# A change to a kernel

A Trainium2 kernel in Tile. Each change is traced through the code before it is run; then its result is given, and at the end why.

## The inputs

From the reference program:

~~~python
D_MODEL = 1024
BATCH = 1
SEQ = 512
DEPTH = 1
LN_EPS = 1e-5
RMS_EPS = 1e-6
GLA_HEADS = 4
GLA_DK = D_MODEL // 2
GLA_DV = D_MODEL
GLA_HK = GLA_DK // GLA_HEADS
GLA_HV = GLA_DV // GLA_HEADS
GLA_GATE_RANK = 16
GLA_TAU = 16.0
GLA_CHUNK = 64
MLA_HEADS = 8
MLA_Q_RANK = 384
MLA_KV_RANK = 256
MLA_NOPE = 128
MLA_ROPE = 64
MLA_V = 128
MLA_QK = MLA_NOPE + MLA_ROPE
ROPE_THETA = 10000.0
Q_BLOCK = 128
D_FF = 4 * D_MODEL
N_BRANCH = 2
DEEPNORM_ALPHA = (2.0 * DEPTH) ** 0.25
DEEPNORM_BETA = (8.0 * DEPTH) ** -0.25
IN_SPLITS = (GLA_DK, GLA_DK, GLA_DV, GLA_DV, GLA_GATE_RANK, MLA_Q_RANK, MLA_KV_RANK + MLA_ROPE, N_BRANCH * D_MODEL)
D_IN = sum(IN_SPLITS)
kernel_name = 'hybrid_gla_mla_deepnorm_block'
~~~

The reference program's inputs, by name, type and shape:

~~~text
x: float32 [1, 512, 1024]
positions: int32 [1, 512]
ln_in_g: float32 [1024]
ln_in_b: float32 [1024]
w_in: float32 [1, 1024, 5840]
w_gla_a2: float32 [1, 16, 512]
b_gla_a2: float32 [1, 512]
gla_norm_g: float32 [1, 1024]
w_o_gla: float32 [1, 1024, 1024]
q_a_norm_g: float32 [1, 384]
w_q_b: float32 [1, 384, 1536]
kv_a_norm_g: float32 [1, 256]
w_kv_b: float32 [1, 256, 2048]
w_o_mla: float32 [1, 1024, 1024]
b_gate: float32 [1, 2048]
w_out: float32 [1, 1024, 1024]
ln1_g: float32 [1, 1024]
ln1_b: float32 [1, 1024]
w_ff1: float32 [1, 1024, 4096]
w_ff2: float32 [1, 4096, 1024]
ln2_g: float32 [1, 1024]
ln2_b: float32 [1, 1024]
~~~

## The kernel

This version passes the check below.

~~~python
import math
from contextlib import ExitStack
import numpy as np
import concourse.bass as bass
import concourse.tile as tile
from concourse import mybir
from concourse._compat import with_exitstack
F32 = mybir.dt.float32
F32R = mybir.dt.float32r
BF = mybir.dt.bfloat16
I32 = mybir.dt.int32
U8 = mybir.dt.uint8
AF = mybir.ActivationFunctionType
ALU = mybir.AluOpType
AX = mybir.AxisListType
P = 128
T = 512
D = 1024
NT = T // P
NK = D // P
LN_EPS = 1e-5
RMS_EPS = 1e-6
GH = 4
HV = 256
MH = 8
QR = 384
KVR = 256
NOPE = 128
ROPE = 64
HQ = NOPE + ROPE
DFF = 4 * D
ALPHA = 2.0 ** 0.25
C_Q, C_K, C_V, C_R, C_A, C_G = 0, 512, 1024, 2048, 3072, 3792
LAT = 720
LQ = 16
LKV = 400
LKR = 656
MAGIC = 12582912.0
TWO_PI_1 = 6.28125
TWO_PI_2 = 0.0019350051879882812
TWO_PI_3 = 2.0 * math.pi - TWO_PI_1 - TWO_PI_2
PI_F = float(np.nextafter(np.float32(math.pi), np.float32(0.0)))
LEVELS = (1, 2, 4, 8, 16, 32, 64)
PACK_A = P + 2 * NK
PACK_B = 3 + 2 + NK + GH + 2 * NK + 2 * NK + P + 32
@with_exitstack
def tile_hybrid_block(ctx: ExitStack, tc: tile.TileContext, I, out, dbg=None):
    nc = tc.nc
    dbg = dbg or {}
    consts = ctx.enter_context(tc.tile_pool(name="consts", bufs=1))
    wp = ctx.enter_context(tc.tile_pool(name="wp", bufs=3))
    pa = ctx.enter_context(tc.tile_pool(name="pa", bufs=32))
    pb = ctx.enter_context(tc.tile_pool(name="pb", bufs=22))
    sm = ctx.enter_context(tc.tile_pool(name="sm", bufs=4))
    pm = ctx.enter_context(tc.tile_pool(name="pm", bufs=4, space=bass.MemoryType.PSUM))
    px = ctx.enter_context(tc.tile_pool(name="px", bufs=4, space=bass.MemoryType.PSUM))
    uid = [0]
    def nm(s):
        uid[0] += 1
        return f"{s}_{uid[0]}"
    def A(shape, dt=F32, n="a"):
        return pa.tile(shape, dt, tag="A", name=nm(n))
    def B(shape, dt=F32, n="b"):
        return pb.tile(shape, dt, tag="B", name=nm(n))
    def S(shape, dt=F32, n="s"):
        return sm.tile(shape, dt, tag=n, name=nm(n))
    def MM(n="mm"):
        return pm.tile([P, T], F32, tag="mm", name=nm(n))
    def PX(shape=(P, T), dt=F32, n="px"):
        return px.tile(list(shape), dt, tag="px", name=nm(n))
    def f(ap):
        return ap.bitcast(F32)
    act = nc.scalar.activation
    vtt = nc.vector.tensor_tensor
    vts = nc.vector.tensor_scalar
    stt = nc.vector.scalar_tensor_tensor
    gtt = nc.gpsimd.tensor_tensor
    mm = nc.tensor.matmul
    def bcast_row(name):
        t = A([P, D], F32, "bc")
        src = I[name]
        nc.scalar.dma_start(t, bass.AP(tensor=src.tensor, offset=src.offset, ap=[[0, P], [1, D]]))
        return t
    def split(src, hi, lo, scale=None):
        if scale is None:
            act(hi, src, AF.Copy)
            vtt(lo, src, f(hi), op=ALU.subtract)
        else:
            act(hi, src, AF.Copy, scale=scale)
            stt(lo, src, scale, f(hi), op0=ALU.mult, op1=ALU.subtract)
    ca = consts.tile([P, PACK_A], F32, name="ca")
    nc.scalar.dma_start(ca, I["c_pack_a"])
    xt = []
    def load_x(*tts):
        for tt in tts:
            t = A([P, D], F32, "x")
            for c in (slice(0, T), slice(T, D)) if tt == 0 else (slice(0, D),):
                nc.sync.dma_start(t[:, c], I["x"][tt * P:(tt + 1) * P, c])
            xt.append(t)
    load_x(0, 1)
    ident = ca[:, 0:P]
    g_in = ca[:, P:P + NK]
    b_in = ca[:, P + NK:P + 2 * NK]
    mhalf = consts.tile([P, 8], F32, name="mhalf")
    nc.vector.memset(mhalf, -0.5)
    identr = consts.tile([P, P], F32R, name="identr")
    identb = consts.tile([P, P], BF, name="identb")
    negb = consts.tile([P, P], BF, name="negb")
    stream = []
    st = {"dma": 0, "spl": 0}
    DMA_AHEAD, SPLIT_AHEAD = 2, 1
    def plan(name, c0, n, k_lo=0, k_hi=None, heads=None, res=False):
        w = I[name]
        K = w.shape[0] // P
        k_hi = K if k_hi is None else k_hi
        idx = []
        for k0 in range(k_lo, k_hi, 2):
            nk = min(2, k_hi - k0)
            if heads is None:
                src = w.rearrange("(k p) n -> p k n", p=P)
                dmas = [(slice(0, nk), src[:, k0:k0 + nk, c0:c0 + n], None)]
            else:
                hw, h0, nh = heads
                src = w.rearrange("(k p) (h c) -> p k h c", p=P, c=hw)
                cw = n // nh
                dmas = [(kk, src[:, k0 + kk, h0:h0 + nh, c0:c0 + cw], cw) for kk in range(nk)]
            idx.append(len(stream))
            stream.append({"dmas": dmas, "nk": nk, "n": n, "res": res})
        return {"idx": idx, "nk": k_hi - k_lo}
    def pump(i):
        while st["dma"] < min(len(stream), i + 1 + DMA_AHEAD):
            e = stream[st["dma"]]
            raw = wp.tile([P, 2, T], F32, tag="wraw", name=nm("wraw"))
            for sl, src, cw in e["dmas"]:
                dst = raw[:, sl, :e["n"]]
                if cw is not None:
                    dst = dst.rearrange("p (h c) -> p h c", c=cw)
                nc.sync.dma_start(dst, src)
            e["raw"] = raw
            st["dma"] += 1
        while st["spl"] < min(len(stream), i + 2 + SPLIT_AHEAD):
            e = stream[st["spl"]]
            if st["spl"] > i + SPLIT_AHEAD and not e["res"]:
                break
            nk, n = e["nk"], e["n"]
            if e["res"]:
                hi, lo = A([P, 2, T], F32R, "whr"), A([P, 2, T], F32R, "wlr")
            else:
                hi = wp.tile([P, 2, T], F32R, tag="whi", bufs=2, name=nm("whi"))
                lo = wp.tile([P, 2, T], F32R, tag="wlo", bufs=2, name=nm("wlo"))
            raw = e.pop("raw")
            st["ins"] = act(hi[:, :nk, :n], raw[:, :nk, :n], AF.Copy)
            vtt(lo[:, :nk, :n], raw[:, :nk, :n], f(hi[:, :nk, :n]), op=ALU.subtract)
            e["w"] = (hi, lo)
            st["spl"] += 1
    def weights(pl, k):
        i = pl["idx"][k // 2]
        pump(i)
        hi, lo = stream[i]["w"]
        return hi[:, k % 2, :], lo[:, k % 2, :]
    active = []
    def spawn(g):
        active.append(g)
        return g
    def step(g):
        try:
            next(g)
        except StopIteration:
            active.remove(g)
    WID = [2]
    def tick(width):
        for g in list(active[:width or WID[0]]):
            step(g)
    def finish(*gs):
        while any(g in active for g in gs):
            for g in list(active):
                if g in gs:
                    step(g)
    def gemm_fm(pl, xs, n, evac, width=None, toks=slice(0, T), accs=None):
        na = n // P
        accs = accs or [MM() for _ in range(na)]
        for k in range(pl["nk"]):
            hi, lo = weights(pl, k)
            xh, xl = xs[k][:, 0, toks], xs[k][:, 1, toks]
            first, last = k == 0, k == pl["nk"] - 1
            for a in range(na):
                c = slice(a * P, (a + 1) * P)
                o = accs[a][:, toks]
                mm(o, hi[:, c], xh, start=first, stop=False)
                mm(o, hi[:, c], xl, start=False, stop=False)
                mm(o, lo[:, c], xh, start=False, stop=last)
            if not last:
                tick(width)
        if evac is not None:
            for a in range(na):
                evac(a, accs[a])
                if a == na // 2 - 1:
                    pump(pl["idx"][-1] + 1)
        tick(width)
        return accs
    def gemm_tm(pls, xs, n, evac, width=None, tts=range(NT), guard=None):
        accs = {}
        share = n <= 256 and len(pls) == 1 and len(tts) == NT
        nk = pls[0]["nk"]
        for k in range(nk):
            ws = [weights(pl, k) for pl in pls]
            first, last = k == 0, k == nk - 1
            for tt in tts:
                c = slice(tt * P, (tt + 1) * P)
                xh, xl = xs[k][:, 0, c], xs[k][:, 1, c]
                for j, (hi, lo) in enumerate(ws):
                    if first:
                        if share and tt % 2:
                            accs[tt, j] = accs[tt - 1, j][:, 256:]
                        else:
                            accs[tt, j] = MM()
                    o = accs[tt, j][:, :n]
                    opens = first and not (share and tt % 2)
                    mm(o, xh, hi[:, :n], start=opens, stop=False, skip_group_check=share)
                    mm(o, xh, lo[:, :n], start=False, stop=False, skip_group_check=share)
                    mm(o, xl, hi[:, :n], start=False, stop=last, skip_group_check=share)
            if not last:
                tick(width)
        if guard:
            guard()
        todo = [(tt, j) for tt in tts for j in range(len(pls))]
        for i, (tt, j) in enumerate(todo):
            evac(tt, j, accs[tt, j])
            if i == len(todo) // 2 - 1:
                pump(pls[-1]["idx"][-1] + 1)
        tick(width)
    half = LAT // 2
    PL = {}
    for i in range(2):
        PL["lat", i] = plan("w_in", C_A + i * half, half, res=True)
    PL["q"] = plan("w_in", C_Q, T)
    PL["k"] = plan("w_in", C_K, T)
    for hp in range(2):
        PL["v", hp] = plan("w_in", C_V + hp * T, T)
        PL["r", hp] = plan("w_in", C_R + hp * T, T)
    def plan_qr(g):
        PL["qr", g] = plan("w_q_b", NOPE, 4 * ROPE, heads=(HQ, 4 * g, 4))
    for br in range(2):
        for mb in range(2):
            PL["g", br, mb] = plan("w_in", C_G + br * D + mb * T, T)
        plan_qr(br)
    def plan_pair(pr):
        PL["qn", pr] = plan("w_q_b", 0, 2 * P, heads=(HQ, 2 * pr, 2))
        PL["kn", pr] = plan("w_kv_b", 0, 2 * P, heads=(2 * P, 2 * pr, 2))
        PL["mv", pr] = plan("w_kv_b", P, 2 * P, heads=(2 * P, 2 * pr, 2))
    PL["yg", 0] = plan("w_o_gla", 0, T)
    plan_pair(0)
    PL["yg", 1] = plan("w_o_gla", T, T)
    plan_pair(1)
    plan_pair(2)
    plan_pair(3)
    for mb in range(2):
        PL["ym", mb] = plan("w_o_mla", mb * T, T)
    def plan_zip(key, specs):
        pls = [{"idx": [], "nk": 8} for _ in specs]
        for k0 in range(0, 8, 2):
            for j, (name, c0, kb, res) in enumerate(specs):
                pls[j]["idx"] += plan(name, c0, T, kb + k0, kb + k0 + 2, res=res)["idx"]
        PL[key] = pls
    plan_zip("out", [("w_out", 0, 0, True), ("w_out", T, 0, True)])
    FC = (12, 12, 8)
    fb = 0
    for ci, nb in enumerate(FC):
        for b in range(nb // 4):
            PL["f1", ci, b] = plan("w_ff1", (fb + 4 * b) * P, T, res=(ci == 0 and b == 0))
        if ci < 2:
            for nh in range(2):
                PL["f2", ci, nh] = plan("w_ff2", nh * T, T, fb, fb + nb)
        else:
            plan_zip("f2last", [("w_ff2", 0, fb, True), ("w_ff2", T, fb, True)])
        fb += nb
    def ln_rows(src, dst, mv, on_act=False):
        bst = S([P, 2, 6], F32, "bst")
        for j in range(2):
            nc.vector.bn_stats(bst[:, j, :], src[:, j * T:(j + 1) * T])
        nc.vector.bn_aggr(mv, bst)
        vts(mv[:, 1:2], mv[:, 1:2], LN_EPS, None, op0=ALU.add)
        gtt(mv[:, 1:2], mv[:, 1:2], mhalf[:, 0:1], op=ALU.pow)
        if on_act:
            nmr = S([P, 1], F32, "nmr")
            stt(nmr, mv[:, 0:1], -1.0, mv[:, 1:2], op0=ALU.mult, op1=ALU.mult)
            act(dst, src, AF.Identity, scale=mv[:, 1:2], bias=nmr)
        else:
            vts(dst, src, mv[:, 0:1], mv[:, 1:2], op0=ALU.subtract, op1=ALU.mult)
    def ln_transpose(rows, g, b, outs, hf, alt=False):
        tk = slice(hf * 256, (hf + 1) * 256)
        for k in range(NK):
            if len(outs) <= k:
                outs.append(A([P, 2, T], F32R, "hT"))
            p = MM() if alt and k in (4, 5) else PX()
            for i in range(2):
                nc.tensor.transpose(p[:, i * P:(i + 1) * P], rows[2 * hf + i][:, k * P:(k + 1) * P], ident)
            tmp = B([P, 256], F32, "lnt")
            act(outs[k][:, 0, tk], p[:, :256], AF.Identity, scale=g[:, k:k + 1], bias=b[:, k:k + 1])
            if alt and k % 2:
                act(tmp, p[:, :256], AF.Identity, scale=g[:, k:k + 1], bias=b[:, k:k + 1])
            else:
                vts(tmp, p[:, :256], g[:, k:k + 1], b[:, k:k + 1], op0=ALU.mult, op1=ALU.add)
            yield vtt(outs[k][:, 1, tk], tmp, f(outs[k][:, 0, tk]), op=ALU.subtract)
    mvin = consts.tile([P, NT, 2], F32, name="mvin")
    hT = []
    def ln_in0():
        for tt in range(2):
            ln_rows(xt[tt], xt[tt], mvin[:, tt, :], on_act=tt == 0)
        yield from ln_transpose(xt, g_in, b_in, hT, 0, alt=True)
    pump(-1)
    last_in = list(ln_in0())[6]
    act(identr, ident, AF.Copy)
    act(identb, ident, AF.Copy)
    cb = consts.tile([P, PACK_B], F32, name="cb")
    nc.scalar.dma_start(cb, I["c_pack_b"])
    cut = np.cumsum([0, 3, 2, NK, GH, 2 * NK, NK, NK, P, 32]).tolist()
    qag, kvg, glg, bga, bgt, ln1g, ln1b, neg, invf = [cb[:, cut[i]:cut[i + 1]] for i in range(9)]
    posi = consts.tile([P, NT], I32, name="posi")
    nc.scalar.dma_start(posi, I["positions"].rearrange("(t p) -> p t", p=P))
    lmask = consts.tile([P, len(LEVELS), 64], U8, name="lmask")
    lmi = B([P, len(LEVELS), 64], I32, "lmi")
    nc.scalar.dma_start(lmi, I["c_lmask"])
    wa2 = B([80, T], F32, "wa2")
    nc.gpsimd.memset(wa2, 0.0)
    for i in range(3):
        nc.scalar.dma_start(wa2[32 * i:32 * i + 16, :], I["w_gla_a2"])
    hbg = consts.tile([P, 2 * NK], F32, name="hbg")
    cs2 = consts.tile([P, NT, ROPE], F32, name="cs2")
    sn2 = consts.tile([P, NT, ROPE], F32, name="sn2")
    def prep():
        with tc.issue_after(last_in.ins):
            vts(hbg, bgt, 0.5, None, op0=ALU.mult)
            nc.vector.tensor_copy(negb, neg)
            nc.vector.tensor_copy(lmask, lmi)
        posf = consts.tile([P, NT], F32, name="posf")
        with tc.issue_after(last_in.ins):
            nc.vector.tensor_copy(posf, posi)
        ang = B([P, NT, 32], F32, "ang")
        for tt in range(NT):
            vts(ang[:, tt, :], invf, posf[:, tt:tt + 1], None, op0=ALU.mult)
        yield
        angs = []
        for sh in (0.0, 0.25):
            kq = B([P, NT, 32], F32, "kq")
            vts(kq, ang, 1.0 / (2.0 * math.pi), sh, op0=ALU.mult, op1=ALU.add)
            vts(kq, kq, MAGIC, None, op0=ALU.add)
            vts(kq, kq, MAGIC, None, op0=ALU.subtract)
            r = B([P, NT, 32], F32, "rr")
            stt(r, kq, -TWO_PI_1, ang, op0=ALU.mult, op1=ALU.add)
            stt(r, kq, -TWO_PI_2, r, op0=ALU.mult, op1=ALU.add)
            stt(r, kq, -TWO_PI_3, r, op0=ALU.mult, op1=ALU.add)
            vts(r, r, sh * 2.0 * math.pi, PI_F, op0=ALU.add, op1=ALU.min)
            vts(r, r, -PI_F, None, op0=ALU.max)
            angs.append(r)
            yield
        act(sn2[:, :, 32:], angs[0], AF.Sin)
        act(cs2[:, :, :32], angs[1], AF.Sin)
        nc.vector.tensor_copy(cs2[:, :, 32:], cs2[:, :, :32])
        vts(sn2[:, :, :32], sn2[:, :, 32:], -1.0, None, op0=ALU.mult)
        yield
    def rope(src, cs, sn, dst, tmp, tmp2):
        vtt(tmp, src, cs, op=ALU.mult)
        vtt(tmp2[..., 0:32], src[..., 32:64], sn[..., 0:32], op=ALU.mult)
        vtt(tmp2[..., 32:64], src[..., 0:32], sn[..., 32:64], op=ALU.mult)
        gtt(dst, tmp, tmp2, op=ALU.add)
    lat = [None] * NT
    def ev_lat(i):
        def e(a, j, ps):
            if lat[a] is None:
                lat[a] = A([P, LAT], F32, "lat")
            if (a + i) % 2 == 0:
                nc.vector.tensor_copy(lat[a][:, i * half:(i + 1) * half], ps[:, :half])
            else:
                act(lat[a][:, i * half:(i + 1) * half], ps[:, :half], AF.Copy)
        return e
    QK = [None] * GH
    def ev_q(a, ps):
        QK[a] = A([P, 2, T], F32, "qk")
        act(QK[a][:, 1, :], ps, AF.Copy, scale=P ** -0.5)
    def ev_k(a, ps):
        nc.vector.tensor_copy(QK[a][:, 0, :], ps)
    qlT, ckT, GL, KKs = [], [], [], []
    aT = B([80, T], F32R, "aT")
    wa = B([80, T], F32R, "wa")
    def rms_T(c0, n, g, outs):
        ss = S([P, NT], F32, "ss")
        for tt in range(NT):
            j = B([P, T], F32, "sqj")
            with tc.issue_after(st["ins"].ins):
                act(j[:, :n], lat[tt][:, c0:c0 + n], AF.Square, accum_out=ss[:, tt:tt + 1])
        vts(ss, ss, 1.0 / n, RMS_EPS, op0=ALU.mult, op1=ALU.add)
        rs = S([P, NT], F32, "rs")
        gtt(rs, ss, mhalf[:, :NT], op=ALU.pow)
        yield
        for tt in range(NT):
            vts(lat[tt][:, c0:c0 + n], lat[tt][:, c0:c0 + n], rs[:, tt:tt + 1], None, op0=ALU.mult)
        yield
        for k in range(n // P):
            p = PX()
            for tt in range(NT):
                nc.tensor.transpose(p[:, tt * P:(tt + 1) * P], lat[tt][:, c0 + k * P:c0 + (k + 1) * P], ident)
            yield
            o = A([P, 2, T], F32R, "latT")
            split(p, o[:, 0, :], o[:, 1, :], scale=g[:, k:k + 1])
            outs.append(o)
    t_ln = [None]
    def latents():
        p = PX()
        for tt in range(NT):
            nc.tensor.transpose(p[:16, tt * P:(tt + 1) * P], lat[tt][:, 0:16], ident)
        act(wa, wa2, AF.Copy)
        vtt(wa[64:80], wa2[64:80], f(wa[64:80]), op=ALU.subtract)
        act(aT, wa2, AF.Copy, scale=0.0)
        yield
        for i in (0, 2):
            act(aT[32 * i:32 * i + 16], p[:16, :], AF.Copy)
        at = B([16, T], F32, "at")
        vtt(at, p[:16, :], f(aT[0:16]), op=ALU.subtract)
        nc.vector.tensor_copy(aT[32:48], at)
        yield
        azs = []
        for h in range(GH):
            z = PX()
            mm(z, wa[:, h * P:(h + 1) * P], aT, start=True, stop=True)
            az = B([P, T], F32, "az")
            last = act(az, z, AF.Abs, bias=bga[:, h:h + 1])
            g = B([P, T], F32, "g")
            vts(g, z, bga[:, h:h + 1], 0.0, op0=ALU.add, op1=ALU.min)
            azs.append(az)
            GL.append(g)
            if h % 2 == 1:
                yield
        with tc.issue_after(last.ins):
            for h in range(GH):
                last = act(azs[h], azs[h], AF.Exp, scale=-1.0)
        yield
        with tc.issue_after(last.ins):
            for h in range(GH):
                last = act(azs[h], azs[h], AF.Ln, bias=1.0)
        t_ln[0] = last
        for h in range(GH):
            gtt(GL[h], GL[h], azs[h], op=ALU.subtract)
        yield
    def latents2():
        yield from rms_T(LQ, QR, qag, qlT)
        yield from rms_T(LKV, KVR, kvg, ckT)
        kr = B([P, NT, ROPE], F32, "kr")
        kt1 = B([P, NT, ROPE], F32, "kt1")
        kt2 = B([P, NT, ROPE], F32, "kt2")
        for tt in range(NT):
            rope(lat[tt][:, LKR:LKR + ROPE], cs2[:, tt, :], sn2[:, tt, :], kr[:, tt, :], kt1[:, tt, :], kt2[:, tt, :])
        yield
        krh = B([P, NT, 2, ROPE], F32R, "krh")
        krl = B([P, NT, ROPE], F32R, "krl")
        for i in range(2):
            act(krh[:, :, i, :], kr, AF.Copy)
        vtt(krl, kr, f(krh[:, :, 0, :]), op=ALU.subtract)
        yield
        KK = A([P, 2, T], F32R, "KK")
        p = PX(dt=F32R)
        for tt in range(NT):
            nc.tensor.transpose(p[:, tt * P:(tt + 1) * P], krh[:, tt].rearrange("p a b -> p (a b)"), identr)
        act(KK[:, 0, :], f(p), AF.Copy)
        p = PX(dt=F32R)
        for tt in range(NT):
            nc.tensor.transpose(p[:ROPE, tt * P:(tt + 1) * P], krl[:, tt, :], identr)
        yield
        act(KK[:ROPE, 1, :], f(p[:ROPE]), AF.Copy)
        KKs.append(KK)
    def lr(t2, s):
        v = t2[:, 0, :]
        return bass.AP(tensor=v.tensor, offset=v.offset, ap=[v.ap[0], [2 * s, T // (2 * s)], [T + s, 2], [1, s]])
    def pairs(v, s):
        return v.rearrange("p (n two s) -> p n two s", two=2, s=s)
    Vh = [None] * GH
    Rg = [None] * GH
    ogT = [None] * NK
    def proj_v(hp, guard=None):
        hs = (2 * hp, 2 * hp + 1)
        def e(a, j, ps):
            for i, h in enumerate(hs):
                if Vh[h] is None:
                    Vh[h] = (A([P, NT, HV], F32R, "vh"), A([P, NT, HV], F32R, "vl"))
                split(ps[:, i * HV:(i + 1) * HV], Vh[h][0][:, a, :], Vh[h][1][:, a, :])
        gemm_tm([PL["v", hp]], hT, T, e, guard=guard)
    def proj_r(hp):
        hs = (2 * hp, 2 * hp + 1)
        def e(a, j, ps):
            th = B([P, T], F32, "th")
            act(th, ps, AF.Tanh, scale=0.5)
            for i, h in enumerate(hs):
                if Rg[h] is None:
                    Rg[h] = A([P, NT, HV], F32, "rg")
                stt(Rg[h][:, a, :], th[:, i * HV:(i + 1) * HV], 1.0, ps[:, i * HV:(i + 1) * HV],
                    op0=ALU.add, op1=ALU.mult)
        gemm_tm([PL["r", hp]], hT, T, e)
    SS = [None] * GH
    def gla_levels(h):
        qk = QK[h]
        QK[h] = None
        rp = A([P, 2, T], F32, "rp")
        nc.vector.tensor_copy(rp[:, 1, :], GL[h])
        nc.gpsimd.memset(rp[:, 0, :], 0.0)
        SD = B([P, NT, P], F32, "SD")
        p = PX()
        for tt in range(NT):
            c = slice(tt * P, (tt + 1) * P)
            mm(p[:, c], qk[:, 0, c], qk[:, 1, c], start=True, stop=True)
        yield
        vtt(SD, p.rearrange("p (t i) -> p t i", i=P), ident[:, None, :].to_broadcast([P, NT, P]), op=ALU.mult)
        SDf = SD.rearrange("p t i -> p (t i)")
        s128 = s256 = None
        def vec(s):
            E = B([P, T], F32, "E")
            act(pairs(E, s), lr(rp, s), AF.Exp, scale=1.0 / 16.0)
            M = B([P, T], F32, "M")
            vtt(pairs(M, s), pairs(E, s), lr(qk, s), op=ALU.mult)
            if s < 256:
                Rv, Pv = pairs(rp[:, 0, :], s), pairs(rp[:, 1, :], s)
                n = T // (2 * s)
                gtt(Rv[:, :, 0, :], Rv[:, :, 0, :], Pv[:, :, 1, s - 1:s].to_broadcast([P, n, s]), op=ALU.add)
                gtt(Pv[:, :, 1, :], Pv[:, :, 1, :], Pv[:, :, 0, s - 1:s].to_broadcast([P, n, s]), op=ALU.add)
            return M
        def take(s, p):
            nonlocal s128, s256
            if s <= 64:
                n = 64 // s
                mk = lmask[:, LEVELS.index(s), :].rearrange("p (n s) -> p n s", s=s)
                nc.vector.copy_predicated(
                    SDf.rearrange("p (t n two s) -> p t n two s", t=NT, two=2, s=s)[:, :, :, 1, :],
                    mk[:, None].to_broadcast([P, NT, n, s]),
                    p[:, :256].rearrange("p (t n s) -> p t n s", t=NT, s=s))
            elif s == 128:
                s128 = B([P, 2, 2, P], F32R, "s128")
                split(p[:, :256].rearrange("p (a b) -> p a b", b=P), s128[:, 0], s128[:, 1])
            else:
                s256 = A([P, 2, 2, 2 * P], F32R, "s256")
                split(p.rearrange("p (a b) -> p a b", b=256), s256[:, 0], s256[:, 1])
        s = 1
        M = vec(1)
        yield
        prev = None
        while s < T:
            p = PX()
            if s <= 64:
                for tt in range(NT):
                    c = slice(tt * P, (tt + 1) * P)
                    mm(p[:, tt * 64:(tt + 1) * 64].rearrange("p (n s) -> p n s", s=s), M[:, c],
                       pairs(M[:, c], s)[:, :, 1, :], start=True, stop=True)
            elif s == 128:
                for i in range(2):
                    mm(p[:, i * P:(i + 1) * P], M[:, 2 * i * P:(2 * i + 1) * P],
                       M[:, (2 * i + 1) * P:(2 * i + 2) * P], start=True, stop=True)
            else:
                for j in range(2):
                    mm(p[:, j * 256:(j + 1) * 256], M[:, j * P:(j + 1) * P], M[:, 256:], start=True, stop=True)
            if prev is not None:
                take(*prev)
            prev = (s, p)
            s *= 2
            if s < T:
                M = vec(s)
            yield
        sd = A([P, 2, NT, P], F32R, "sd")
        act(sd[:, 0], SD, AF.Copy)
        gtt(sd[:, 1], SD, f(sd[:, 0]), op=ALU.subtract)
        take(*prev)
        SS[h] = (sd, s128, s256)
        yield
    def gla_out(h):
        while SS[h] is None or Vh[h] is None or Rg[h] is None:
            yield
        sd, s128, s256 = SS[h]
        def blk(j, i, w):
            if i == j:
                return sd[:, w, i, :]
            if j // 2 == i // 2:
                return s128[:, w, j // 2, :]
            return s256[:, w, j, (i - 2) * P:(i - 1) * P]
        vh, vl = Vh[h]
        ss = S([P, NT], F32, "gss")
        ps = []
        for i in range(NT):
            if i % 2 == 0:
                ps.append(PX())
            o = ps[i // 2][:, (i % 2) * HV:(i % 2 + 1) * HV]
            for j in range(i + 1):
                mm(o, blk(j, i, 0), vh[:, j, :], start=j == 0, stop=False)
                mm(o, blk(j, i, 0), vl[:, j, :], start=False, stop=False)
                mm(o, blk(j, i, 1), vh[:, j, :], start=False, stop=j == i)
            sq = B([P, HV], F32, "osq")
            act(sq, o, AF.Square, accum_out=ss[:, i:i + 1])
            if i >= 1:
                yield
        vts(ss, ss, 4.0 / HV, 4.0 * RMS_EPS, op0=ALU.mult, op1=ALU.add)
        rs = S([P, NT], F32, "grs")
        gtt(rs, ss, mhalf[:, :NT], op=ALU.pow)
        yield
        og = [B([P, 2, HV], F32, "og") for _ in range(2)]
        for i in range(NT):
            o = ps[i // 2][:, (i % 2) * HV:(i % 2 + 1) * HV]
            stt(og[i // 2][:, i % 2, :], o, rs[:, i:i + 1], Rg[h][:, i, :], op0=ALU.mult, op1=ALU.mult)
        yield
        for kk in range(2):
            k = 2 * h + kk
            p = PX()
            for tt in range(NT):
                nc.tensor.transpose(p[:, tt * P:(tt + 1) * P], og[tt // 2][:, tt % 2, kk * P:(kk + 1) * P], ident)
            yield
            o = A([P, 2, T], F32R, "ogT")
            split(p, o[:, 0, :], o[:, 1, :], scale=glg[:, k:k + 1])
            ogT[k] = o
    omT = [None] * MH
    STAG = 3
    QS = [None] * MH
    scale = HQ ** -0.5
    def mla_qr(g):
        qst = []
        def ev_qr(a, j, ps):
            src = ps[:, :4 * ROPE].rearrange("p (h c) -> p h c", c=ROPE)
            csb = cs2[:, a, None, :].to_broadcast([P, 4, ROPE])
            snb = sn2[:, a, None, :].to_broadcast([P, 4, ROPE])
            t1 = B([P, 4, ROPE], F32, "rt1")
            t2 = B([P, 4, ROPE], F32, "rt2")
            rope(src, csb, snb, t1, t1, t2)
            q2 = B([P, 4, 2, ROPE], F32R, "q2")
            split(t1, q2[:, :, 0, :], q2[:, :, 1, :], scale=scale)
            qst.append(q2)
        gemm_tm([PL["qr", g]], qlT, 4 * ROPE, ev_qr)
        def tr():
            for h in range(4):
                p = PX(dt=F32R)
                for tt in range(NT):
                    nc.tensor.transpose(p[:, tt * P:(tt + 1) * P], qst[tt][:, h].rearrange("p a b -> p (a b)"), identr)
                yield
                q = B([P, T], F32R, "QS")
                act(q, f(p), AF.Copy)
                QS[4 * g + h] = q
        return spawn(tr())
    def mla_pair(pr):
        vt = [None] * NT
        qn = [None] * 2
        kn = [None] * 2
        def ev_v(a, j, ps):
            t = B([P, 2, 256], F32R, "mv")
            split(ps[:, :256], t[:, 0, :], t[:, 1, :])
            vt[a] = t
        def ev_n(dst, sc):
            def e(a, ps):
                dst[a] = A([P, 2, T], F32R, "qn")
                split(ps, dst[a][:, 0, :], dst[a][:, 1, :], scale=sc)
            return e
        gemm_fm(PL["qn", pr], qlT, 256, ev_n(qn, scale))
        gemm_fm(PL["kn", pr], ckT, 256, ev_n(kn, None))
        return ([spawn(mla_head(2 * pr + a, a, qn[a], kn[a], vt)) for a in range(2)],
                lambda guard=None: gemm_tm([PL["mv", pr]], ckT, 256, ev_v, guard=guard))
    def mla_head(h, hl, qn, kn, vt):
        for _ in range(STAG * hl):
            yield
        KK, qs = KKs[0], QS[h]
        Ps = []
        P02 = B([P, T], F32, "P02")
        for i in range(NT):
            n = P * (i + 1)
            nn = max(n, 2 * P)
            c = slice(i * P, (i + 1) * P)
            p = PX()
            o = p[:, :nn]
            mm(o, qn[:, 0, c], kn[:, 0, :nn], start=True, stop=False)
            mm(o, qn[:, 0, c], kn[:, 1, :nn], start=False, stop=False)
            mm(o, qn[:, 1, c], kn[:, 0, :nn], start=False, stop=False)
            mm(o, qs[:, c], KK[:, 0, :nn], start=False, stop=False)
            mm(o, qs[:ROPE, c], KK[:ROPE, 1, :nn], start=False, stop=False)
            mm(p[:, c], identb, negb, start=False, stop=True)
            mx = S([P, 1], F32, "mx")
            nc.vector.tensor_reduce(mx, p[:, :n], axis=AX.X, op=ALU.max, negate=True)
            Pm = P02[:, :P] if i == 0 else P02[:, P:] if i == 2 else B([P, T], F32, "Pm")
            sme = S([P, 1], F32, "sme")
            act(Pm[:, :n], p[:, :n], AF.Exp, bias=mx, accum_out=sme)
            nc.vector.reciprocal(sme, sme)
            vts(Pm[:, :n], Pm[:, :n], sme, None, op0=ALU.mult)
            Ps.append(Pm)
            if i != 0:
                yield
        PT = [A([P, 2, T], F32R, "PT0"), A([P, 2, T], F32R, "PT1"), B([P, 2, 256], F32R, "PT2")]
        plan_t = ([(i, 0, i) for i in range(4)], [(i - 1, 1, i) for i in range(1, 4)] + [(3, 3, 3)],
                  [(i - 2, 2, i) for i in range(2, 4)])
        for b, (pl, pt) in enumerate(zip(plan_t, PT)):
            n = len(pl) * P
            p = PX()
            for cc, j, i in pl:
                nc.tensor.transpose(p[:, cc * P:(cc + 1) * P], Ps[i][:, j * P:(j + 1) * P], ident)
            split(p[:, :n], pt[:, 0, :], pt[:, 1, :])
            if b != 1:
                yield
        PT0, PT1, PT2 = PT
        while vt[NT - 1] is None:
            yield
        o = PX()
        for j in range(NT):
            c = slice(hl * P, (hl + 1) * P)
            vh, vl = vt[j][:, 0, c], vt[j][:, 1, c]
            if j == 0:
                ph, pl, od = PT0[:, 0, :], PT0[:, 1, :], o
            elif j == 1:
                ph, pl, od = PT1[:, 0, :384], PT1[:, 1, :384], o[:, 128:]
            elif j == 2:
                ph, pl, od = PT2[:, 0, :], PT2[:, 1, :], o[:, 256:]
            else:
                ph, pl, od = PT1[:, 0, 384:], PT1[:, 1, 384:], o[:, 384:]
            mm(od, vh, ph, start=j == 0, stop=False)
            mm(od, vh, pl, start=False, stop=False)
            mm(od, vl, ph, start=False, stop=j == NT - 1)
        yield
        om = A([P, 2, T], F32R, "omT")
        split(o, om[:, 0, :], om[:, 1, :])
        omT[h] = om
    def ln_in1():
        for i in range(4):
            if i == 0:
                load_x(2)
            if i == 2:
                load_x(3)
            yield
        with tc.issue_after(last_in.ins):
            for tt in (2, 3):
                ln_rows(xt[tt], xt[tt], mvin[:, tt, :])
        yield
        yield from ln_transpose(xt, g_in, b_in, hT, 1, alt=False)
    t_ln1 = spawn(ln_in1())
    t_prep = None
    for hf in range(2):
        if hf == 1:
            finish(t_ln1)
            t_prep = spawn(prep())
        for i in range(2):
            gemm_tm([PL["lat", i]], hT, half, ev_lat(i), tts=(2 * hf, 2 * hf + 1))
    t_lat = spawn(latents())
    gemm_fm(PL["q"], hT, T, ev_q)
    t_lat2 = spawn(latents2())
    gemm_fm(PL["k"], hT, T, ev_k)
    finish(t_prep, t_lat)
    lv = [False] * GH
    def lane_levels():
        for h in range(GH):
            yield from gla_levels(h)
            lv[h] = True
    def lane_out():
        for h in range(GH):
            yield from gla_out(h)
    t_lv, t_out = spawn(lane_levels()), spawn(lane_out())
    def levels_upto(h):
        while not lv[h]:
            step(t_lv)
    WID[0] = 3
    proj_v(0)
    proj_r(0)
    finish(t_lat2)
    proj_v(1, lambda: levels_upto(1))
    proj_r(1)
    t_gla = [t_lv, t_out]
    gt = [None] * NK
    for br in range(2):
        for mb in range(2):
            def ev_g(a, ps):
                m = mb * 4 + a
                if gt[m] is None:
                    gt[m] = A([P, 2, T], F32, "gt")
                act(gt[m][:, br, :], ps, AF.Tanh, scale=0.5, bias=hbg[:, br * NK + m:br * NK + m + 1])
            gemm_fm(PL["g", br, mb], hT, T, ev_g)
        mla_qr(br)
    hT = None
    def y_gla(mb):
        def ev_y(a, ps):
            g = gt[mb * 4 + a]
            stt(g[:, 0, :], g[:, 0, :], 1.0, ps, op0=ALU.add, op1=ALU.mult)
        gemm_fm(PL["yg", mb], ogT, T, ev_y)
    mT = []
    def y_mla(mb):
        def ev_y2(a, ps):
            g = gt[mb * 4 + a]
            stt(g[:, 1, :], g[:, 1, :], 1.0, ps, op0=ALU.add, op1=ALU.mult)
            vtt(g[:, 0, :], g[:, 0, :], g[:, 1, :], op=ALU.add)
            m = A([P, 2, T], F32R, "mT")
            split(g[:, 0, :], m[:, 0, :], m[:, 1, :], scale=0.5)
            mT.append(m)
        gemm_fm(PL["ym", mb], omT_lazy, T, ev_y2)
    class Lazy:
        def __getitem__(self, h):
            while omT[h] is None:
                tick(2)
            return omT[h]
    omT_lazy = Lazy()
    finish(*t_gla)
    WID[0] = 2
    y_gla(0)
    WID[0] = 4
    t0, mv = mla_pair(0)
    mv()
    y_gla(1)
    t1, mv = mla_pair(1)
    mv(lambda: finish(*t0))
    t2, mv = mla_pair(2)
    mv(lambda: finish(*t1))
    t3, mv = mla_pair(3)
    mv(lambda: finish(*t2))
    y_mla(0)
    res = []
    def residual():
        bg, bb = bcast_row("ln_in_g"), bcast_row("ln_in_b")
        for tt in range(NT):
            t = A([P, D], F32, "res")
            nc.sync.dma_start(t, I["x"][tt * P:(tt + 1) * P, :])
            res.append(t)
        yield
        vts(bg, bg, ALPHA, None, op0=ALU.mult)
        vts(bb, bb, ALPHA, None, op0=ALU.mult)
        for tt in range(NT):
            t = res[tt]
            vts(t, t, mvin[:, tt, 0:1], mvin[:, tt, 1:2], op0=ALU.subtract, op1=ALU.mult)
            gtt(t, t, bg, op=ALU.mult)
            gtt(t, t, bb, op=ALU.add)
            yield
    t_res = spawn(residual())
    y_mla(1)
    finish(t_res)
    def ev_res(a, j, ps):
        vtt(res[a][:, j * T:(j + 1) * T], ps, res[a][:, j * T:(j + 1) * T], op=ALU.add)
    h1T = []
    def ln1(hf):
        for tt in (2 * hf, 2 * hf + 1):
            mv = S([P, 2], F32, "mv")
            ln_rows(res[tt], res[tt], mv)
            yield
        for k, _ in enumerate(ln_transpose(res, ln1g, ln1b, h1T, hf)):
            if k % 2:
                yield
    gemm_tm(PL["out"], mT, T, ev_res, tts=(0, 1))
    t_ln = spawn(ln1(0))
    gemm_tm(PL["out"], mT, T, ev_res, tts=(2, 3))
    finish(t_ln)
    t_ln = spawn(ln1(1))
    accs = gemm_fm(PL["f1", 0, 0], h1T, T, None, toks=slice(0, 256))
    finish(t_ln)
    def residual1():
        bg, bb = bcast_row("ln1_g"), bcast_row("ln1_b")
        yield
        vts(bg, bg, ALPHA, None, op0=ALU.mult)
        vts(bb, bb, ALPHA, None, op0=ALU.mult)
        for tt in range(NT):
            gtt(res[tt], res[tt], bg, op=ALU.mult)
            gtt(res[tt], res[tt], bb, op=ALU.add)
            yield
    def ln2(tt, bst=None):
        mv = S([P, 2], F32, "mv")
        r = res[tt]
        if bst is None:
            bst = S([P, 2, 6], F32, "bst")
            for j in range(2):
                nc.vector.bn_stats(bst[:, j, :], r[:, j * T:(j + 1) * T])
        nc.vector.bn_aggr(mv, bst)
        vts(mv[:, 1:2], mv[:, 1:2], LN_EPS, None, op0=ALU.add)
        gtt(mv[:, 1:2], mv[:, 1:2], mhalf[:, 0:1], op=ALU.pow)
        for j in range(2):
            c = slice(j * T, (j + 1) * T)
            stt(r[:, c], r[:, c], mv[:, 0:1], bg[:, c], op0=ALU.subtract, op1=ALU.mult)
            stt(r[:, c], r[:, c], mv[:, 1:2], bb[:, c], op0=ALU.mult, op1=ALU.add)
            nc.sync.dma_start(out[tt * P:(tt + 1) * P, c], r[:, c])
        yield
    for ci, nb in enumerate(FC):
        hid = []
        def ev_h(a, ps):
            hh = A([P, 2, T], F32R, "hid")
            r = B([P, T], F32, "relu")
            act(r, ps, AF.Relu)
            act(hh[:, 0, :], r, AF.Square)
            gtt(r, r, r, op=ALU.mult)
            vtt(hh[:, 1, :], r, f(hh[:, 0, :]), op=ALU.subtract)
            hid.append(hh)
        for b in range(nb // 4):
            if ci == 0 and b == 0:
                gemm_fm(PL["f1", ci, b], h1T, T, ev_h, toks=slice(256, T), accs=accs)
                spawn(residual1())
            else:
                gemm_fm(PL["f1", ci, b], h1T, T, ev_h)
        if ci < 2:
            for nh in range(2):
                gemm_tm([PL["f2", ci, nh]], hid, T, lambda a, j, ps: ev_res(a, nh, ps))
        else:
            bg, bb = bcast_row("ln2_g"), bcast_row("ln2_b")
            gemm_tm(PL["f2last"], hid, T, ev_res, tts=(0, 1))
            spawn(ln2(0))
            spawn(ln2(1))
            gemm_tm(PL["f2last"], hid, T, ev_res, tts=(2,))
            spawn(ln2(2))
            tt, r, bst = 3, res[3], S([P, 4, 6], F32, "bst4")
            for c0, n in ((0, T), (T, 256), (T + 256, 256)):
                acc = MM()[:, :n]
                ws = slice(c0 % T, c0 % T + n)
                for k in range(nb):
                    hi, lo = weights(PL["f2last"][c0 // T], k)
                    xh, xl = hid[k][:, 0, tt * P:], hid[k][:, 1, tt * P:]
                    mm(acc, xh, hi[:, ws], start=k == 0, stop=False)
                    mm(acc, xh, lo[:, ws], start=False, stop=False)
                    mm(acc, xl, hi[:, ws], start=False, stop=k == nb - 1)
                    tick(None)
                vtt(r[:, c0:c0 + n], acc, r[:, c0:c0 + n], op=ALU.add)
                for j in range(c0 // 256, (c0 + n) // 256):
                    nc.vector.bn_stats(bst[:, j, :], r[:, j * 256:(j + 1) * 256])
            finish(spawn(ln2(3, bst)))
_FLAT = {
    'x': (T, D), 'positions': (T,), 'ln_in_g': (D,), 'ln_in_b': (D,), 'w_in': (D, 5840), 'w_gla_a2': (16, 512),
    'w_o_gla': (D, D), 'w_q_b': (QR, MH * HQ), 'w_kv_b': (KVR, MH * 256), 'w_o_mla': (D, D), 'w_out': (D, D),
    'ln1_g': (D,), 'ln1_b': (D,), 'w_ff1': (D, DFF), 'w_ff2': (DFF, D), 'ln2_g': (D,), 'ln2_b': (D,),
}
def _host(inputs):
    arrays = {n: np.ascontiguousarray(np.asarray(inputs[n]).reshape(s)) for n, s in _FLAT.items()}
    def cols(name):
        return np.asarray(inputs[name]).reshape(-1, P).T
    e = np.arange(0, ROPE, 2, dtype=np.float32) / np.float32(ROPE)
    invf = (np.float32(1.0) / np.power(np.float32(10000.0), e)).astype(np.float32)
    i = np.arange(P)
    neg = np.where(i[:, None] >= i[None, :], 0.0, -1e30).astype(np.float32)
    lm = np.zeros((P, len(LEVELS), 64), np.int32)
    for li, s in enumerate(LEVELS):
        right = i.reshape(-1, 2, s)[:, 1, :].reshape(-1)
        lm[:, li] = (i[:, None] // (2 * s) == right[None, :] // (2 * s)) & ((i[:, None] // s) % 2 == 0)
    arrays['c_lmask'] = lm
    arrays['c_pack_a'] = np.ascontiguousarray(np.concatenate(
        [np.eye(P, dtype=np.float32), cols('ln_in_g'), cols('ln_in_b')], axis=1))
    arrays['c_pack_b'] = np.ascontiguousarray(np.concatenate(
        [cols(n) for n in ('q_a_norm_g', 'kv_a_norm_g', 'gla_norm_g', 'b_gla_a2', 'b_gate', 'ln1_g', 'ln1_b')]
        + [neg, np.broadcast_to(invf, (P, 32))], axis=1))
    return arrays
def kernel(**inputs):
    import concourse.bacc as _bacc
    import concourse.tile as _tile
    from concourse.bass_utils import run_bass_kernel_spmd as _run
    nc = _bacc.Bacc("TRN2", target_bir_lowering=False, num_devices=1)
    arrays, aps = {}, {}
    for name, a in _host(inputs).items():
        arrays[f"in_{name}_dram"] = a
        aps[name] = nc.dram_tensor(f"in_{name}_dram", a.shape, mybir.dt.from_np(a.dtype), kind="ExternalInput").ap()
    o = nc.dram_tensor("out_0_dram", (T, D), F32, kind="ExternalOutput").ap()
    with _tile.TileContext(nc, schedule_with_timeline_sim=True) as tc:
        tile_hybrid_block(tc, aps, o)
    r = _run(nc, [arrays], core_ids=[0])
    return r.results[0]["out_0_dram"].reshape(1, T, D)
~~~

## The check

Each version is built for the chip and then run in the instruction-level simulator with its race detector on. The run must end, and the outputs must be finite and agree with the reference within bounds. A version can fail by a data race, a semaphore race, a deadlock, NaN or inf, wrong values, a read of memory that it has not written, or a refusal by the build. The simulator fills memory that was never written with NaN and refuses most reads of bytes that still belong to an earlier tile. Tile gives a tile its slot at its first write; tiles of one tag take their slots in the order in which the code first writes them, while other ready work may be reordered; a deadlock over slots is found when the kernel is built.

## Change 1, to the kernel above

~~~diff
--- before.py
+++ after.py
@@ -58,8 +58,9 @@
     def nm(s):
         uid[0] += 1
         return f"{s}_{uid[0]}"
+    TAG_C = ('h0', 'qn', 'PT1', 'res', 'bc', 'hid1')
     def A(shape, dt=F32, n="a"):
-        return pa.tile(shape, dt, tag="A", name=nm(n))
+        return pa.tile(shape, dt, tag="C" if n in TAG_C else "A", bufs=8 if n in TAG_C else 24, name=nm(n))
     def B(shape, dt=F32, n="b"):
         return pb.tile(shape, dt, tag="B", name=nm(n))
     def S(shape, dt=F32, n="s"):
@@ -84,10 +85,10 @@
     def split(src, hi, lo, scale=None):
         if scale is None:
             act(hi, src, AF.Copy)
-            vtt(lo, src, f(hi), op=ALU.subtract)
+            return vtt(lo, src, f(hi), op=ALU.subtract)
         else:
             act(hi, src, AF.Copy, scale=scale)
-            stt(lo, src, scale, f(hi), op0=ALU.mult, op1=ALU.subtract)
+            return stt(lo, src, scale, f(hi), op0=ALU.mult, op1=ALU.subtract)
     ca = consts.tile([P, PACK_A], F32, name="ca")
     nc.scalar.dma_start(ca, I["c_pack_a"])
     xt = []
@@ -287,11 +288,11 @@
             act(dst, src, AF.Identity, scale=mv[:, 1:2], bias=nmr)
         else:
             vts(dst, src, mv[:, 0:1], mv[:, 1:2], op0=ALU.subtract, op1=ALU.mult)
-    def ln_transpose(rows, g, b, outs, hf, alt=False):
+    def ln_transpose(rows, g, b, outs, hf, alt=False, n="h0"):
         tk = slice(hf * 256, (hf + 1) * 256)
         for k in range(NK):
             if len(outs) <= k:
-                outs.append(A([P, 2, T], F32R, "hT"))
+                outs.append(A([P, 2, T], F32R, n))
             p = MM() if alt and k in (4, 5) else PX()
             for i in range(2):
                 nc.tensor.transpose(p[:, i * P:(i + 1) * P], rows[2 * hf + i][:, k * P:(k + 1) * P], ident)
@@ -656,7 +657,7 @@
         return ([spawn(mla_head(2 * pr + a, a, qn[a], kn[a], vt)) for a in range(2)],
                 lambda guard=None: gemm_tm([PL["mv", pr]], ckT, 256, ev_v, guard=guard))
     def mla_head(h, hl, qn, kn, vt):
-        for _ in range(STAG * hl):
+        for _ in range((0 if h == MH - 1 else STAG) * hl):
             yield
         KK, qs = KKs[0], QS[h]
         Ps = []
@@ -714,7 +715,7 @@
             mm(od, vl, ph, start=False, stop=j == NT - 1)
         yield
         om = A([P, 2, T], F32R, "omT")
-        split(o, om[:, 0, :], om[:, 1, :])
+        st["om"] = split(o, om[:, 0, :], om[:, 1, :])
         omT[h] = om
     def ln_in1():
         for i in range(4):
@@ -783,7 +784,7 @@
             stt(g[:, 1, :], g[:, 1, :], 1.0, ps, op0=ALU.add, op1=ALU.mult)
             vtt(g[:, 0, :], g[:, 0, :], g[:, 1, :], op=ALU.add)
             m = A([P, 2, T], F32R, "mT")
-            split(g[:, 0, :], m[:, 0, :], m[:, 1, :], scale=0.5)
+            st["om"] = split(g[:, 0, :], m[:, 0, :], m[:, 1, :], scale=0.5)
             mT.append(m)
         gemm_fm(PL["ym", mb], omT_lazy, T, ev_y2)
     class Lazy:
@@ -814,8 +815,9 @@
             nc.sync.dma_start(t, I["x"][tt * P:(tt + 1) * P, :])
             res.append(t)
         yield
-        vts(bg, bg, ALPHA, None, op0=ALU.mult)
-        vts(bb, bb, ALPHA, None, op0=ALU.mult)
+        with tc.issue_after(st["om"].ins):
+            vts(bg, bg, ALPHA, None, op0=ALU.mult)
+            vts(bb, bb, ALPHA, None, op0=ALU.mult)
         for tt in range(NT):
             t = res[tt]
             vts(t, t, mvin[:, tt, 0:1], mvin[:, tt, 1:2], op0=ALU.subtract, op1=ALU.mult)
@@ -833,7 +835,7 @@
             mv = S([P, 2], F32, "mv")
             ln_rows(res[tt], res[tt], mv)
             yield
-        for k, _ in enumerate(ln_transpose(res, ln1g, ln1b, h1T, hf)):
+        for k, _ in enumerate(ln_transpose(res, ln1g, ln1b, h1T, hf, n="h1")):
             if k % 2:
                 yield
     gemm_tm(PL["out"], mT, T, ev_res, tts=(0, 1))
@@ -871,7 +873,7 @@
     for ci, nb in enumerate(FC):
         hid = []
         def ev_h(a, ps):
-            hh = A([P, 2, T], F32R, "hid")
+            hh = A([P, 2, T], F32R, "hid0" if len(hid) < 8 else "hid1")
             r = B([P, T], F32, "relu")
             act(r, ps, AF.Relu)
             act(hh[:, 0, :], r, AF.Square)
~~~

### Trace

1. The hunks, in order.
- `A()`: pool `pa` is split into tag "C" with 8 slots (names `h0`, `qn`, `PT1`, `res`, `bc`, `hid1`) and tag "A" with 24 slots. Before, one tag had 32.
- `split` returns its VectorE instruction. No data changes.
- `ln_transpose` names its outputs `n`, default `h0`, so `hT` goes to C.
- `mla_head`: head 7 skips its 3 stagger yields. This touches the trace order of `px`, B, S, `PT0`, `PT1`, `omT`.
- `st["om"]` records the `omT` split.
- `st["om"]` records the `mT` split.
- `residual`: two `vts` on `bg`, `bb` get an `issue_after` edge on VectorE.
- `ln1` names `h1T` `h1`, tag A.
- `ev_h`: `hid0` (A) for the first 8 tiles of a chunk, `hid1` (C) for the rest.

2. Space. Slots are 4096 bytes per partition in both tags (`[P, 2, T]` or `[P, D]` of 4 bytes). 24 + 8 = 32 slots, so the total is unchanged. `bufs` is constant within each tag.

3. Does `st["om"]` exist at first use? `y_mla(0)` sets it in `ev_y2` before `spawn(residual())`. It names an instruction traced earlier than the two `vts`, so the edge points backward. `scale=0.5` makes it a `stt` on VectorE, the same engine. No cycle comes from this edge alone.

4. Tag A through the input phase. Tiles: x0, x1 (2), resident lat weights 2 plans × 4 entries × 2 = 16, x2, x3 (4 in all), `lat` 4. During hf=0: 16 + 2 + lat0, lat1 + x2, x3 = 22 at most. x0, x1 are last read in `ln_in0`. At hf=1 x2, x3 have been read by `ln_in1`: 16 + 4 lat = 20. The 24 slots suffice.

5. Tag A through the GLA phase, where `hT` holds all 8 C slots until the last gate gemm.
- After q, k: qk 4, lat 4, qlT 3 = 11, and ckT 2 and KK 1 come in `proj_v(0)`. `lat` frees after the rope in `latents2`, leaving 10.
- `proj_v(0)`: vh, vl 4; `proj_r(0)`: rg 2; levels add rp, s256, sd per head.
- `gla_levels` takes about 12 steps per head; each gemm gives 8 ticks. After `proj_r(0)` (16 ticks): head 0 levels done, head 1 under way.
- At the `proj_v(1)` evacuation levels 0 and 1 are done: fixed 6, qk2, qk3, rp2, sd/s256 up to 4, V 8, rg 2, ogT up to 2. Head 0's out (about 8 steps) ran from tick 16, freeing V 2, rg 1, sd/s256 2. Live about 6+2+1+2+6+1+2 = 20.
- Gates add 8 `gt`: end state 6 + 8 gt + 8 ogT = 22. On the way, after g(0,0), near tick 40: 6 + gt 4 + ogT 4 + V 4 + rg 2 + qk3, rp3 2 + sd2, s256 2 = 24 before head 2's out frees. After g(0,1), near tick 48: gt 8, ogT 6, fixed 6, head 3's V 2, rg 1, sd, s256 2 = 25 if head 3's levels end while nothing else frees; qk3 and rp3 are gone by then.

6. The count of 25 needs checking against 24. `ev_g` allocates `gt[0..3]` at (br 0, mb 0) and `gt[4..7]` at (br 0, mb 1), so 8 are live at tick 48. The tick count must be exact. `gla_levels` yields: 1 (SD matmuls), 1 (`vec(1)`), 9 loop trips (s = 1..256), 1 final: 12 per head. `active` at `proj_v(0)` may hold `t_lat2` first, and `WID` 3 covers all three lanes. Ticks: v0 8, r0 8, v1 7, guard `levels_upto(1)` to step 24 (23 done, one extra), then 1 more: 25. r1: 33. g00: 41. g01: 7 ticks to 48, then evacuation. Step 47 allocates `s256`? The loop trip s=256 (step 47 of the lane) takes s128 only; step 48 allocates `sd` and `s256` of head 3. Both come before `gt[4..7]`.

7. The out lane. `gla_out` yields: 3 in the i loop, 1, 1, 2 = 7, and the last `ogT` split runs into the next head's start. Head 2 needs SS[2] (level step 36) and Rg[2] (first evacuation of r1, before step 33). Within a tick levels step first, so head 2 starts at step 36: 36, 37, 38 matmuls, 39, 40, 41 transpose, 42 ogT4, 43 ogT5. Head 3 starts at step 48, in the same tick: i=0 and i=1, then yield. At the g01 evacuation the live A tiles are qlT 3, ckT 2, KK 1, gt0..3 4, ogT0..5 6, vh3, vl3, rg3 3, sd3, s256 2 = 21, plus gt4..7 = 25.

8. Can any of these free before the 25th? Releases follow the last reader, whatever the trace position, provided those readers can be scheduled. `gt7` waits for a slot. sd3, s256, vh3, vl3 are last read by head 3's i=2, i=3 matmuls, traced in later ticks. Those need a new `px` tile, B tiles `osq` and S tile `gss` (already written); they need no A tile and no `mm` tile. Other ready work may be reordered ahead of the waiting `gt7` activation. B tiles keep code order: `osq` i=2 comes in the closing tick of g01, right after the evacuation; `osq` i=3 comes in the first tick of `mla_qr(0)`, before `ev_qr`'s B tiles. The matmuls alone read sd3 and V. So four slots free without `gt7`. The passing version had 8 + 25 = 33 live against 32 at this same point, which agrees: the situation is unchanged. The suspicion closes.

9. Tag C in the MLA phase. `hT` frees after g(1,1). Pair 0: 4 `qn`/`kn`, PT1 2. Pair 1 adds 4 while pair 0 runs: 8, with pair 0's PT1 possibly later in order. Head timing: 3 score steps, PT allocated at step 4 (head 0), step 7 (head 1). Ticks after spawn: mv 2, `y_gla(1)` 8, so both PT1 precede pair 1, and pair 0's qn/kn are already read. Pair 1 is spawned, then mv gives 2 ticks and qn(2) 3 ticks, kn(2) 2. Order: qk1 ×4, PT1(h2) at tick 4, qn2 ×2 evacuated after tick 4, kn2 ×2 after tick 6, PT1(h3) at tick 7. Head 2's pair is read by step 3 and head 3's by step 6: live 2 + 1 + 4 + 1 ≤ 8. Frees depend only on earlier-traced scores. Pair 3 repeats this, with less stagger.

10. Tag A in MLA. ogT 8 free after `y_gla(1)`. Before that: 22 + PT0 2 + omT. Head 0's PT0 is freed by its PV matmuls before omT0 (step 7, 23+1 = 24 with PT0 of head 1); omT1 follows PT0(h1)'s release. At most 24. Previously `hT`'s 8 slots were spare here, so this is tight but fits. Later: 6 + 8 gt + omT 8 + PT0 2 = 24 at most, with qlT, ckT freeing. Resident `out` weights (16): omT 8, gt4..7, mT 4 = 16 during `y_mla(1)`, the resident entries split from its k=4 on add 6; afterwards mT 8 + 16 = 24, with omT and gt freed.

11. ln1 and FFN. C: bc 2 + res 4, bc freed. During `out` tts (2,3): mT 8 + weights 16 = 24 live, and `ln1(0)` writes h1T. Ticks: 2 LN steps, then h1T 0,1 at tick 3 (after k=2). mT[0..2] and weight entry 0, 1 have had their last reads by then: slots free. `pump` adds resident f1 weights (8): mT, out weights decline in step with k. FFN: h1T 8 + f1 8 + hid0 8 = 24, less; C res 4 + bc 2 + hid1 4 = 10, but `residual1`'s bc are read within about 5 ticks, before hid1: 8. Last chunk: h1T 8, hid0 8, f2last 16 = 32, but h1T frees after the last f1 gemm: 24; only entry 0 to 1 come earlier, 16 + 4. C: res 4 + bc 2.

12. Weighing. No access changes its data; the risk is a slot deadlock. The tightest places are tag A at the g(0,1) evacuation, 25 against 24 (step 8), and at 24 in MLA, with mT plus resident `out` weights, and with hid0 plus f2last, closed because the tiles of the previous stage likely have their last reads without needing a later A tile. The forecast is a pass, with a build deadlock as the remaining possibility.

Verdict before the run: it passes the check (chance of passing: 72 in 100).

### Result

The version passed the check.

## Why change 1 passed

A near version deadlocked:

~~~text
DeadlockException: Deadlock detected!
Tile s256_469_2452 (needed by I-2453, InstActivation from kernel.py::87) is waiting for a slot of tag 'A' of pool 'pa' (bufs=28); all of that tag's slots are held by KK_194_1060, gt_431_2273, gt_432_2275, gt_436_2283, gt_437_2285, h0_12_117, h0_15_125, h0_18_133, h0_21_141, h0_24_149, h0_27_157, h0_30_165, h0_33_173, latT_150_830, latT_155_856, latT_157_876, latT_175_956, latT_180_985, ogT_307_1643, ogT_314_1675, ogT_368_1952, ogT_376_1990, ogT_441_2299, ogT_450_2335, rg_379_2009, sd_468_2449, vh_322_1709, vl_323_1710.
[cut]
~~~

From that version to this one:

~~~diff
--- before.py
+++ after.py
@@ -59,7 +59,7 @@
         uid[0] += 1
         return f"{s}_{uid[0]}"
-    TAG_C = ('PT0', 'PT1', 'res')
+    TAG_C = ('h0', 'qn', 'PT1', 'res', 'bc', 'hid1')
     def A(shape, dt=F32, n="a"):
-        return pa.tile(shape, dt, tag="C" if n in TAG_C else "A", bufs=4 if n in TAG_C else 28, name=nm(n))
+        return pa.tile(shape, dt, tag="C" if n in TAG_C else "A", bufs=8 if n in TAG_C else 24, name=nm(n))
     def B(shape, dt=F32, n="b"):
         return pb.tile(shape, dt, tag="B", name=nm(n))
@@ -86,8 +86,8 @@
         if scale is None:
             act(hi, src, AF.Copy)
-            vtt(lo, src, f(hi), op=ALU.subtract)
+            return vtt(lo, src, f(hi), op=ALU.subtract)
         else:
             act(hi, src, AF.Copy, scale=scale)
-            stt(lo, src, scale, f(hi), op0=ALU.mult, op1=ALU.subtract)
+            return stt(lo, src, scale, f(hi), op0=ALU.mult, op1=ALU.subtract)
     ca = consts.tile([P, PACK_A], F32, name="ca")
     nc.scalar.dma_start(ca, I["c_pack_a"])
@@ -658,5 +658,5 @@
                 lambda guard=None: gemm_tm([PL["mv", pr]], ckT, 256, ev_v, guard=guard))
     def mla_head(h, hl, qn, kn, vt):
-        for _ in range(STAG * hl):
+        for _ in range((0 if h == MH - 1 else STAG) * hl):
             yield
         KK, qs = KKs[0], QS[h]
@@ -716,5 +716,5 @@
         yield
         om = A([P, 2, T], F32R, "omT")
-        split(o, om[:, 0, :], om[:, 1, :])
+        st["om"] = split(o, om[:, 0, :], om[:, 1, :])
         omT[h] = om
     def ln_in1():
@@ -785,5 +785,5 @@
             vtt(g[:, 0, :], g[:, 0, :], g[:, 1, :], op=ALU.add)
             m = A([P, 2, T], F32R, "mT")
-            split(g[:, 0, :], m[:, 0, :], m[:, 1, :], scale=0.5)
+            st["om"] = split(g[:, 0, :], m[:, 0, :], m[:, 1, :], scale=0.5)
             mT.append(m)
         gemm_fm(PL["ym", mb], omT_lazy, T, ev_y2)
@@ -816,6 +816,7 @@
             res.append(t)
         yield
-        vts(bg, bg, ALPHA, None, op0=ALU.mult)
-        vts(bb, bb, ALPHA, None, op0=ALU.mult)
+        with tc.issue_after(st["om"].ins):
+            vts(bg, bg, ALPHA, None, op0=ALU.mult)
+            vts(bb, bb, ALPHA, None, op0=ALU.mult)
         for tt in range(NT):
             t = res[tt]
~~~

The place that the message names is tag 'A' near the end of `gla_levels` for head 3, where the last level step writes `sd` and then `s256`. The deciding rule comes from the message: a tile waits for a slot of its tag, and the build deadlocks when no holder can be released.

In the near version the eight `h0` tiles share tag 'A' (`bufs=28`). The message lists 8 `h0`, 1 `KK`, 5 `latT`, 4 `gt`, 6 `ogT`, `rg`, `sd`, `vh`, `vl`: 28 holders. `s256_469_2452` is the 29th. The code's last readers of `sd`, `vh`, `vl` are head 3's matmuls for i = 2 and 3, which read `s256`; `h0` still has gate gemms to come; they need `mm` tiles, and all four are held by the accumulators of g(0,1) until `ev_g` writes `gt[4..7]`, which follow `s256` in write order.

This version puts `'h0'` in `TAG_C` with `bufs=8`. Tag 'A' then holds 28 − 8 = 20 tiles, and `s256` is the 21st of 24. Three `gt` tiles take the remaining slots; the fourth waits only until head 3's matmuls, which need no new A tile, release `sd`, `s256`, `vh`, `vl`. The near deadlock gave no program. A chip run of this version: not run.

The trace in hindsight. Steps 6 to 8 decided it: 21 live tiles match the message's 28 holders less 8 `h0` plus `s256`.

False steps:
- Step 6, "to step 24 (23 done, one extra), then 1 more: 25": `lv[1] = True` runs only when the lane resumes after head 1's last `yield`, at step 25, so the guard takes two extra steps. The counts are 26, 34, 42 and 49, and head 3's `sd` and `s256` (step 48) come in the sixth tick of g(0,1). The count of 21 stands.
- Step 7, "before step 33": the evacuation of r1 comes before step 34.
- Step 8, "`osq` i=2 comes in the closing tick of g01": by the same shift i=2 is traced in the seventh tick, before the evacuation, and i=3 in the closing tick.
- Step 9, "PT1(h2) at tick 4" and "PT1(h3) at tick 7": those ticks call `A()` for `PT1` but write only `PT0`. `PT1` is first written one step later, at ticks 5 and 8, so PT1(h2) follows the two `qn` tiles of pair 2.
- Step 11, "mT 8 + weights 16 = 24 live" and "slots free": `pump` splits three resident f1 entries (6 A tiles) already at the end of the `out` gemm for tts (0,1), so they precede h1T in write order. Of the 7 slots freed by k=2 they take 6, and h1T 1 waits for the matmuls of k=3, which need no new A tile.

Steps 9 to 11 rested on approximate tick counts; the result settles that no slot deadlock arises there.

To carry over. When one pool tag is split into two with fewer slots each, count the live tiles per tag at each peak in write order, and check that the last readers of at least one holder do not need the tile left waiting, directly or through write order or the slots of another tag.
